# A change to a kernel

A Trainium2 kernel in raw Bass. Each change is traced through the code before it is run; then its result is given, and at the end why.

## The inputs

From the reference program:

~~~python
D_MODEL = 1024
BATCH = 1
SEQ = 512
DEPTH = 2
DEC_BATCH = 8
DEC_SEQ = 1
PAST_LEN = 4096
PAGE_SIZE = 128
N_MIXERS = 2
N_A_LAYERS = (DEPTH + 1) // 2
N_B_LAYERS = DEPTH // 2
D_CONV = D_MODEL
CONV_A_W = 3
D_RNN = D_MODEL
N_RG_BLOCKS = 8
RG_BLOCK = D_RNN // N_RG_BLOCKS
CONV_B_W = 4
RG_C = 8.0
N_GROUPS = 4
EXP_PER_GROUP = 8
N_EXPERTS = N_GROUPS * EXP_PER_GROUP
TOP_K = 2
D_EXPERT = 512
MOE_BLOCK = 128
ALPHA = (2.0 * DEPTH) ** 0.25
BETA = (8.0 * DEPTH) ** -0.25
LN_EPS = 1e-5
kernel_name = "hybrid_shortconv_rglru_hmoe_step"
~~~

The reference program's inputs, by name, type and shape:

~~~text
x_prompt: float32 [1, 512, 1024]
x_sample: float32 [8, 1, 1024]
state_conv_a: float32 [1, 8, 2, 1024]
state_conv_b: float32 [1, 8, 3, 1024]
state_h: float32 [1, 8, 1024]
a_w_in: float32 [1, 1024, 3072]
a_conv_w: float32 [1, 3, 1024]
a_w_out: float32 [1, 1024, 1024]
b_w_in: float32 [1, 1024, 2048]
b_conv_w: float32 [1, 4, 1024]
b_conv_b: float32 [1, 1024]
b_gate_a_w: float32 [1, 8, 128, 128]
b_gate_a_b: float32 [1, 1024]
b_gate_x_w: float32 [1, 8, 128, 128]
b_gate_x_b: float32 [1, 1024]
b_lambda: float32 [1, 1024]
b_w_out: float32 [1, 1024, 1024]
ln1_g: float32 [2, 1024]
ln1_b: float32 [2, 1024]
ln2_g: float32 [2, 1024]
ln2_b: float32 [2, 1024]
moe_w_group: float32 [2, 1024, 4]
moe_w_expert: float32 [2, 1024, 32]
moe_w_gate: float32 [2, 32, 1024, 512]
moe_w_up: float32 [2, 32, 1024, 512]
moe_w_down: float32 [2, 32, 512, 1024]
~~~

## The kernel

This version passes the check below. Parts that the changes do not touch are left out, as marked.

~~~python
from contextlib import ExitStack
import concourse.bass as bass
from concourse import mybir
F32 = mybir.dt.float32
BF16 = mybir.dt.bfloat16
I32 = mybir.dt.int32
ALU = mybir.AluOpType
ACT = mybir.ActivationFunctionType
AX = mybir.AxisListType.X
P = 128
D = 1024
KT = D // P
SEQ = 512
DEC = 8
T = SEQ + DEC
TT = 104
NT = T // TT
LAST = SEQ - (NT - 1) * TT
HALF = T // 2
DEPTH = 2
ALPHA = (2.0 * DEPTH) ** 0.25
# ... lines 22 to 25 left out
GROUPS = 4
EPG = 8
NE = GROUPS * EPG
TOPK = 2
FE = 512
# ... lines 31 to 37 stand in the diff
RING = 9
# ... lines 39 to 44 stand in the diff
R_WA = R_SA + DEC * (WA - 1)
R_SB = R_WA + WA
# ... lines 47 to 53 left out
R_B1 = R_G1 + DEPTH
R_G2 = R_B1 + DEPTH
R_B2 = R_G2 + DEPTH
NROW = R_B2 + DEPTH
U_IN = (KT, KT // 2 + 1)
U_OUT = 2
POS_IN = (0, U_IN[0] + U_OUT + 3 * NE)
POS_OUT = (POS_IN[0] + U_IN[0], POS_IN[1] + U_IN[1])
POS_EXP = (POS_OUT[0] + U_OUT, POS_OUT[1] + U_OUT)
UNROLL = 3
# ... lines 64 to 68 left out
NC = GROUPS + NE
TRIPS = (NE - HEAD - 1) // UNROLL
TAIL = range(HEAD + TRIPS * UNROLL, NE - 1)
END = NE - 1
def ring_slot(pos):
    return pos % RING
# ... lines 75 to 78 left out
        return 3
    return 2 if POS_IN[1] <= pos < POS_OUT[1] else 1
# ... lines 81 to 87 stand in the diff
        def sb(name, shape, dt=F32):
            return ctx.enter_context(nc.sbuf_tensor(name, shape, dt))
        def sem(name):
            return ctx.enter_context(nc.semaphore(name))
# ... lines 92 to 98 stand in the diff
        Bt = sb("Bt", [P, KT * T])
        C = sb("C", [P, 6 * D])
        feat = sb("feat", [P, KT, NROW])
        wr = sb("wr", [P, KT, NC + 2])
        wsq = sb("wsq", [P, NC + 2])
        gb = sb("gb", [P, 2 * DEPTH, KT])
        ident = sb("ident", [P, P])
        conv0 = sb("conv0", [P, DEPTH, KT, DEC])
        spx = sb("spx", [P, 6, KT])
# ... lines 108 to 114 stand in the diff
        rev = sb("rev", [TT, NE])
# ... lines 116 to 128 stand in the diff
        pad = C[:, 9 * T:10 * T + WB - 1]
        xk = [C[:TT, i * D:(i + 1) * D] for i in range(NT)]
        sq, sq_sum = C[:, T:2 * T], C[:, 0:T]
        wb = C[:, 2 * T:2 * T + KT * NC].rearrange("p (k c) -> p k c", k=KT)
        csum = C[:, 2 * T + KT * NC:2 * T + (KT + 2) * NC].rearrange("p (a c) -> p a c", a=2)
# ... lines 134 to 141 stand in the diff
            n = 1
            for s in shape[1:]:
                n *= s
            v = Bt[:shape[0], rt[0]:rt[0] + n]
            rt[0] += n
            if len(shape) == 3:
                v = v.rearrange("p (a b) -> p a b", a=shape[1])
            if len(shape) == 4:
                v = v.rearrange("p (a b c) -> p a b c", a=shape[1], b=shape[2])
            return v
# ... lines 152 to 161 stand in the diff
        cnt = route([TT, NE])
        nbl = route([TT, NE])
# ... lines 164 to 185 stand in the diff
        yo = [A[:, 3 * D + KT * ROWS:4 * D], Bt[:, 7 * 512:8 * 512], C[:, 5 * D + 512:6 * D]]
        x_in = sems("x_in", NT)
# ... lines 188 to 190 left out
        consts = sem("consts")
# ... lines 192 to 199 left out
        L = range(DEPTH)
# ... lines 201 to 253 left out
        idx_mm = sem("idx_mm")
        idx_ok = [sem(f"idx_ok{l}") for l in L]
        over_done = [sem(f"over_done{l}") for l in L]
        gath = [sem(f"gath{l}_{j}") for l in L for j in range(UNROLL)]
# ... lines 258 to 266 left out
        y_out = sems("y_out", UNROLL)
        v_cur = [sem(f"v_cur{l}") for l in L]
# ... lines 269 to 279 left out
        v_out = [sem(f"v_out{l}") for l in L]
        zero_ok = sem("zero_ok")
        zero_out = sem("zero_out")
        end_ok = sem("end_ok")
# ... lines 284 to 286 left out
        rows_in_sb = sems("rows_in_sb", NT)
# ... lines 288 to 301 left out
        def all_rows_out(engine, l):
            for j in range(UNROLL):
                engine.wait_ge(y_out[j], rows_target(l + 1, j, 0))
        block = ctx.enter_context(nc.Block())
        @block.sync
        def _(sp):
            def room(pos, off=0):
                if pos >= RING:
                    sp.wait_ge(freed, pos - RING + 1 + off)
            def expert(l, pos, e, off=0):
                for u, w in enumerate((gates, ups, downs)):
                    room(pos + u, off)
                    s = ring_slot(pos + u)
                    out = ring[:, s, :] if u < 2 else ring[:, s, :].rearrange("p (h n) -> p h n", h=2)
                    sp.dma_start(out, w[l][e]).then_inc(loaded[s], 16)
            def input_unit0(c):
                for j in range(3):
                    out = ring[:, ring_slot(c), :KT * 3 * P].rearrange("p (k j q) -> p k j q", k=KT, j=3)
                    sp.dma_start(out[:, :, j, :], w_in0[:, :, j, c, :]).then_inc(loaded[ring_slot(c)], 16)
            def rows_back(l):
# ... lines 322 to 328 stand in the diff
            def input_unit1(m):
                pos = POS_IN[1] + m
                room(pos)
                for j in range(2):
# ... lines 333 to 339 stand in the diff
            first_unit(1)
            first_unit(2)
            first_unit(0)
            for l in L:
# ... lines 344 to 346 left out
                else:
                    rows_back(0)
                    for m in range(KT // 2):
                        if m == KT // 2 - 1:
                            sp.wait_ge(sq2_ok, NT)
# ... lines 352 to 354 left out
                    for j, w in enumerate((w_ga, w_gx)):
                        out = ring[:, ring_slot(pos), j * D:(j + 1) * D].rearrange("p (n q) -> p n q", n=KT)
                        sp.dma_start(out, w).then_inc(loaded[ring_slot(pos)], 16)
                    router_weights(sp, 1)
                for u in range(U_OUT):
                    pos = POS_OUT[l] + u
                    room(pos)
                    out = ring[:, ring_slot(pos), :].rearrange("p (k n) -> p k n", k=KT // 2)
# ... lines 363 to 371 stand in the diff
                    expert(l, POS_EXP[l] + 3 * e, e)
                with sp.Fori(0, TRIPS) as i:
                    for j in range(UNROLL):
                        expert(l, POS_EXP[l] + 3 * (HEAD + j), i * UNROLL + (HEAD + j), i * (3 * UNROLL))
                for e in (*TAIL, END):
                    expert(l, POS_EXP[l] + 3 * e, e)
                sp.wait_ge(idx_ok[l], 2)
                n_over = sp.value_load(over_i[0:1, OVER:OVER + 1], min_val=0, max_val=OVER)
                with sp.If(n_over > 0):
                    sp.wait_ge(y_mm[l], END)
                    with sp.Fori(0, n_over) as o:
                        sp.wait_ge(v_y[l], o + 1)
                        e = sp.value_load(over_i[0:1, bass.ds(o, 1)], min_val=0, max_val=NE - 1)
                        for u, w in enumerate((gates, ups, downs)):
                            s = ring_slot(POS_EXP[l] + 3 * (END - 1) + u)
                            out = ring[:, s, :] if u < 2 else ring[:, s, :].rearrange("p (h n) -> p h n", h=2)
                            sp.dma_start(out, w[l][e]).then_inc(v_load[l], 16)
                    sp.wait_ge(over_done[l], 1)
# ... lines 390 to 392 left out
        def _(pool):
            n = [0]
            def step(ins):
                n[0] += 1
                ins.then_inc(pool_c, 1)
                pool.wait_ge(pool_c, n[0])
            step(pool.memset(ident[:, :], 0.0))
            step(pool.memset(before[:, :], 1.0))
            pool.affine_select(out=ident[:, :], in_=ident[:, :], compare_op=ALU.not_equal, fill=1.0,
                               base=0, pattern=[[-1, P]], channel_multiplier=1).then_inc(consts, 1)
            pool.affine_select(out=before[:, :], in_=before[:, :], compare_op=ALU.is_gt, fill=0.0,
                               base=0, pattern=[[1, TT]], channel_multiplier=-1).then_inc(consts, 1)
            pool.memset(zeros, 0.0).then_inc(zero_ok, 1)
            pool.memset(ones[:, :], 1.0).then_inc(consts, 1)
            pool.memset(half_neg[:, :], -0.5).then_inc(consts, 1)
            pool.memset(wr[:, :, NC:NC + 1], 1.0).then_inc(consts, 1)
# ... lines 409 to 416 stand in the diff
                      allow_small_or_imprecise_dtypes=True).then_inc(consts, 1)
            pool.iota(destid[:, :, :], pattern=[[2, TOPK], [4 * TT, NT]], base=-NODEST, channel_multiplier=4,
# ... lines 419 to 425 stand in the diff
                pool.wait_ge(x1_out, 16 * NT * (l + 1))
                pool.wait_ge(turned1, NT * (l + 1))
                pool.wait_ge(idx_ok[l], 1)
                def gather(e):
# ... lines 430 to 456 stand in the diff
                    def settle(j):
                        pool.tensor_tensor(unused[:, 2 * l + j:2 * l + j + 1], half_neg[:, :1], half_neg[:, :1],
# ... lines 459 to 477 stand in the diff
                    pool.wait_ge(var_ok, (l + 1) + l * NT + i + 1)
                    pool.tensor_tensor(stat[:, 3, i:i + 1], stat[:, 2, i:i + 1], half_neg[:, :1],
                                       ALU.pow).then_inc(rstd_ok, 1)
        @block.tensor
        def _(pe):
            def product(bank, lhs, rhs, first=False):
                for k in range(KT):
                    mm = pe.matmul(bank, lhs(k), rhs(k), start=(k == 0), stop=(k == KT - 1))
# ... lines 486 to 488 left out
            def first_turn(i):
                pe.wait_ge(x_in[i], 16 if i < NT - 1 else 32)
# ... lines 491 to 493 left out
                turn_tile(xtok[:, i, :], FIRST_BANK[i], 0, i).then_inc(setup_mm, 1)
            def turn_tile(x, bank0, q, i):
                xv = x.rearrange("r (k p) -> r k p", k=KT)
                for k in range(KT):
                    mm = pe.transpose(ps[:, bank0 + k // 4, (k % 4) * TT:(k % 4 + 1) * TT], xv[:, k, :],
                                      ident[:TT, :TT])
                return mm
            def warm(n):
                for _ in range(n):
                    pe.matmul(ps[:, 3, :P], ident[:, :], ident[:, :], start=True, stop=True)
            def conv_product(c, j, n, hf, first=False):
                s = ring_slot(c)
# ... lines 506 to 512 stand in the diff
            pe.wait_ge(setup_dve, NT)
            pe.wait_ge(setup_act, NT)
# ... lines 515 to 521 left out
            for r in range(KT):
                mm = pe.transpose(ps[:, 6 + r // 4, (r % 4) * NROW:(r % 4 + 1) * NROW], rowt[:, r * P:(r + 1) * P],
                                  ident[:NROW, :NROW])
# ... lines 525 to 547 left out
            EARLY = KT - 2
# ... lines 549 to 558 left out
            for l in L:
# ... lines 560 to 613 left out
                for u in range(U_OUT):
                    pe.wait_ge(loaded[ring_slot(POS_OUT[l] + u)], load_target(POS_OUT[l] + u))
# ... lines 616 to 626 left out
                for m in range(KT):
# ... lines 628 to 633 left out
                    done = ((EARLY, 0, 0), (KT - 1, KT - 1, KT - 1))[l]
                    out_part(l, m, done[m] if m < 3 else 0, KT).then_inc(out_mm, 1)
# ... lines 636 to 646 left out
                for i in range(NT):
                    pe.transpose(ps[:TT, 6, i * (NC + 2):(i + 1) * (NC + 2)], lT[:, i * TT:(i + 1) * TT],
                                 ident[:NC + 2, :NC + 2])
                pe.matmul(ps[:TT, 6, 200:200 + 2 * NC], wr[:, 0, NC:NC + 1].broadcast_to([P, TT]),
# ... lines 651 to 660 left out
                                   start=(j == 0), stop=(j == NT - 1))
                mm.then_inc(rank_mm, 1)
# ... lines 663 to 686 stand in the diff
                def project(u, slot, free, prior=True):
                    for k in range(KT):
                        for hf in range(2):
                            col = k * FE + hf * FH
                            mm = pe.matmul(ps[hf * ROWS:(hf + 1) * ROWS, 1, u * FH:(u + 1) * FH],
                                           xgT[:, k, :], ring[:, slot, col:col + FH],
# ... lines 693 to 696 left out
                spare = [ring_slot(POS_EXP[l] + 3 * (END - 1) + u) for u in range(3)]
                def spread_norm(g, b):
                    for r, bank in ((g, (6, 7)), (b, (3, 5))):
                        for k in range(KT):
                            mm = pe.matmul(ps[:TT, bank[k // 4], (k % 4) * P:(k % 4 + 1) * P],
                                           feat[:, k, r:r + 1].broadcast_to([P, TT]), ident[:, :], start=True, stop=True)
                        mm.then_inc(bc_mm, 1)
                def turn_hidden(done, free=False):
# ... lines 705 to 709 left out
                    mm.then_inc(done, 1)
                def down(slot, done):
                    for m in range(FT):
                        at = (m % 2) * P + (m // 2) * ROWS
# ... lines 714 to 717 left out
                    mm.then_inc(done, 1)
                def expert(e, e0, trip=0, more=True, first=False):
# ... lines 720 to 722 left out
                    pe.wait_ge(loaded[slots[0]], load_target(pos) + trip * 16)
                    project(0, slots[0], True, prior=not first)
                    pe.wait_ge(loaded[slots[1]], load_target(pos + 1) + trip * 16)
                    b = (e0 + 1) % UNROLL
                    if more:
                        pe.wait_ge(gath[UNROLL * l + b], 16 * ((e0 + 1) // UNROLL + 1) + trip * 16)
# ... lines 729 to 735 left out
                    pe.wait_ge(loaded[slots[2]], load_target(pos + 2) + trip * 16)
# ... lines 737 to 739 left out
                def turn_end():
                    pe.wait_ge(end_ok, l + 1)
# ... lines 742 to 747 left out
                pe.wait_ge(gath[UNROLL * l], 16)
# ... lines 749 to 763 left out
                pe.wait_ge(idx_ok[l], 2)
                n_over = pe.value_load(over_i[0:1, OVER:OVER + 1], min_val=0, max_val=OVER)
                with pe.If(n_over > 0):
                    pe.wait_ge(y_act[l], END)
# ... lines 768 to 783 left out
                pe.wait_ge(gath[UNROLL * l + END % UNROLL], 16 * (END // UNROLL + 1))
# ... lines 785 to 813 left out
        def _(act):
            n = [0]
            def step(ins):
                n[0] += 1
                ins.then_inc(act_c, 1)
                act.wait_ge(act_c, n[0])
# ... lines 820 to 826 stand in the diff
            rows_in(R_SB, DEC * 3, a["state_conv_b"][0].rearrange("b w d -> (b w) d"))
            rows_in(R_H, DEC, a["state_h"][0])
# ... lines 829 to 831 left out
            rows_in(R_G1, DEPTH, a["ln1_g"])
            rows_in(R_B1, DEPTH, a["ln1_b"])
            rows_in(R_G2, DEPTH, a["ln2_g"])
            rows_in(R_B2, DEPTH, a["ln2_b"])
# ... lines 836 to 838 left out
            for n_, i in enumerate(FIRST_ORDER):
                act.wait_ge(setup_mm, n_ + 1)
# ... lines 841 to 855 left out
            for l in L:
# ... lines 857 to 886 left out
                def norm_rows(q, scale):
                    for v, (out, bank) in enumerate(((gain, (6, 7)), (shift, (3, 5)))):
                        act.wait_ge(bc_mm, 2 * q + v + 1)
                        for h in range(2):
                            ins = act.activation(out[:, h * 512:(h + 1) * 512], ps[:TT, bank[h], :], ACT.Copy, scale=scale)
                    ins.then_inc(bc_ok, 1)
# ... lines 893 to 898 left out
                act.wait_ge(h_done[l], KT)
                for m in range(3):
# ... lines 901 to 907 stand in the diff
                if l == 0:
                    act.dma_start(na_p[0, 0], new_rows[0:2]).then_inc(state_out, 16)
# ... lines 910 to 920 left out
                for i in range(NT):
# ... lines 922 to 925 left out
                    act.dma_start(x1_dram[l][i * TT:(i + 1) * TT, :], xk[i]).then_inc(x1_out, 16)
                act.wait_ge(gsh_ok, l + 1)
                act.activation(gex, gsh, ACT.Exp).then_inc(gex_ok, 1)
# ... lines 929 to 931 left out
                def expert(e, e0, trip=0):
                    act.wait_ge(gu_mm[l], e + 1)
                    act.wait_ge(hid_ok[l], e)
                    act.activation(gated, ps[:, 1, :FH], ACT.Silu).then_inc(silu_ok[l], 1)
# ... lines 936 to 942 stand in the diff
                    if e == 1:
                        act.wait_ge(end_ok, l + 1)
                        norm_rows(l, ALPHA)
                with act.Fori(0, TRIPS) as i:
                    for j in range(UNROLL):
                        expert(i * UNROLL + (HEAD + j), HEAD + j, i)
                for e in TAIL:
                    expert(e, e)
                    if l == 1 and e == TAIL[0]:
                        norm_rows(DEPTH, 1.0)
                act.wait_ge(idx_ok[l], 2)
                n_over = act.value_load(over_i[0:1, OVER:OVER + 1], min_val=0, max_val=OVER)
                with act.If(n_over > 0):
                    all_rows_out(act, l)
                    with act.Fori(0, n_over) as o:
                        act.wait_ge(v_gu[l], o + 1)
# ... lines 959 to 965 stand in the diff
                    act.wait_ge(mean_ok, NT * l + i + 1)
                    act.activation(picks[l][i][:, 0, :], xk[i], ACT.Square, bias=stat[:, 5, i:i + 1], scale=1.0 / 32,
# ... lines 968 to 979 left out
                def result(i):
                    rows = prompt_rows(i)
                    act.wait_ge(x_done2, i + 1)
                    act.dma_start(y_prompt[0, i * TT:i * TT + rows, :], xk[i][:rows]).then_inc(final_out, 16)
                    if rows < TT:
                        act.dma_start(y_sample[:, 0, :], xk[i][rows:]).then_inc(final_out, 16)
# ... lines 986 to 999 left out
        def _(dve):
            n = [0]
            def step(ins):
                n[0] += 1
                ins.then_inc(dve_c, 1)
                dve.wait_ge(dve_c, n[0])
# ... lines 1006 to 1011 stand in the diff
                                ps[:, FIRST_BANK[i], :4 * TT].rearrange("p (k t) -> p k t", k=4)).then_inc(setup_dve, 1)
# ... lines 1013 to 1017 left out
            step(tsc(spx[:, 3, :], lam, -1.0, ALU.mult))
# ... lines 1019 to 1021 left out
            step(tsc(s2, u, 2.0, ALU.add))
# ... lines 1023 to 1025 left out
            step(tsc(y, s2, 1.0 / 17, ALU.mult))
# ... lines 1027 to 1031 left out
            tsc(y, y, -RG_C, ALU.mult).then_inc(lam_ok, 1)
# ... lines 1033 to 1069 left out
            for l in L:
# ... lines 1071 to 1121 left out
                for m in range(KT):
                    dve.wait_ge(out_mm, KT * l + m + 1)
                    stt(halves(xT[:, m, :]), halves(xT[:, m, :]), ALPHA, banks(PAIR[m]), ALU.mult, ALU.add).then_inc(zT_done, 1)
                    if m == 0:
                        dve.wait_ge(wr_in, 32 * (l + 1))
                        dve.wait_ge(gb_in, 16 * 2 * DEPTH)
                        tt(wb, wr[:, :, :NC], feat[:, :, R_B1 + l].unsqueeze(2).broadcast_to([P, KT, NC]), ALU.mult)
                        tt(wr[:, :, :NC], wr[:, :, :NC], feat[:, :, R_G1 + l].unsqueeze(2).broadcast_to([P, KT, NC]),
# ... lines 1130 to 1134 left out
                        add_square(m - 1)
                add_square(KT - 1)
# ... lines 1137 to 1143 stand in the diff
                    return ps[:TT, 6, 200 + c * NC:200 + (c + 1) * NC].unsqueeze(1).broadcast_to([TT, NT, NC])
                raw = ps[:TT, 6, :NT * (NC + 2)].rearrange("p (i c) -> p i c", i=NT)
                step(tsc(stat[:, 0, :], raw[:, :, NC], 1.0 / D, ALU.mult))
                step(tt(stat[:, 1, :], stat[:, 0, :], stat[:, 0, :], ALU.mult))
                step(stt(stat[:, 2, :], raw[:, :, NC + 1], 1.0 / D, stat[:, 1, :], ALU.mult, ALU.subtract))
                tsc(stat[:, 2, :], stat[:, 2, :], 0.0, ALU.max, LN_EPS, ALU.add).then_inc(var_ok, 1)
# ... lines 1150 to 1157 left out
                def v10(k):
                    return s10[:, k, :]
                def over(v, n_):
                    return v.unsqueeze(2).broadcast_to([TT, NT, n_])
                def over10(v, n_):
                    return v.unsqueeze(2).broadcast_to([TT, TOPK * NT, n_])
# ... lines 1164 to 1175 left out
                for k in range(TOPK):
                    step(dve.tensor_reduce(v5(4 + k), elm, AX, ALU.max))
                    step(tt(key, elm, over(v5(4 + k), NE), ALU.is_equal))
                    step(tt(key, key, ranks(NE), ALU.mult))
                    step(dve.tensor_reduce(s10[:, 0, k * NT:(k + 1) * NT], key, AX, ALU.max))
# ... lines 1181 to 1184 left out
                for k in range(TOPK):
                    step(tt(ohtok[:, k], oh[:, k], over(tokid[:, :], NE), ALU.mult))
                tt(v5(7), v5(5), v5(4), ALU.subtract).then_inc(d_ok, 1)
                tt(gsh, gl, over(v5(0), GROUPS), ALU.subtract).then_inc(gsh_ok, 1)
                dve.wait_ge(rank_mm, l + 1)
                ranked = ps[:TT, 7, :NT * NE].unsqueeze(1).broadcast_to([TT, TOPK, NT * NE])
# ... lines 1191 to 1204 stand in the diff
                dve.wait_ge(gex_ok, l + 1)
                step(dve.tensor_reduce(v5(2), gex, AX, ALU.add))
                step(dve.reciprocal(v5(3), v5(2)))
                dve.wait_ge(e_ok, l + 1)
                step(tsc(v5(9), v5(8), 1.0, ALU.add))
# ... lines 1210 to 1212 left out
                step(tt(v10(11), by_expert(oh)[:, :, END], wts[:, :], ALU.mult))
                step(dve.tensor_tensor_scan(cum, wr[:TT, 0, NC:NC + 1].broadcast_to([TT, NE]), nbl, 0.0, ALU.mult, ALU.add))
                step(tt(start, cum, nbl, ALU.subtract))
                step(tt(pv, by_expert(oh), start.unsqueeze(1).broadcast_to([TT, TOPK * NT, NE]), ALU.mult))
                step(dve.tensor_reduce(v10(2), pv, AX, ALU.add))
                step(tt(cmpq, over10(v10(1), MAXQ), thr[:, :].unsqueeze(1).broadcast_to([TT, TOPK * NT, MAXQ]),
                        ALU.is_ge))
                step(dve.tensor_reduce(v10(3), cmpq, AX, ALU.add))
                def overflow():
                    step(stt(v10(4), v10(3), -float(CAP), v10(1), ALU.mult, ALU.add))
                    step(tsc(v10(5), v10(0), -1.0, ALU.mult, float(NE), ALU.add))
                    step(tsc(v10(6), v10(3), 1.0, ALU.is_ge))
                    step(stt(v10(7), v10(2), float(NE - 1), v10(3), ALU.add, ALU.add))
# ... lines 1226 to 1232 stand in the diff
                    for k in range(TOPK):
                        b = slice(k * NT, (k + 1) * NT)
                        tt(blkdest[:, b, :], blkhot[:, b, :], over(destid[:, k, :], OVER), ALU.mult)
                        ins = tt(blkhot[:, b, :], blkhot[:, b, :], over(tokid[:, :], OVER), ALU.mult)
                    ins.then_inc(hot_ok, 1)
                    step(tt(ovcmp, cum[0:1, :].unsqueeze(1).broadcast_to([1, OVER, NE]),
# ... lines 1239 to 1248 stand in the diff
                def turned_rows(done, half, ready, v):
                    dve.wait_ge(done, v)
                    tt(xgT, ps[:, 0, :KT * ROWS].rearrange("p (k t) -> p k t", k=KT),
                       gb[:, 2 * l, :].unsqueeze(2).broadcast_to([P, KT, ROWS]), ALU.mult).then_inc(half, 1)
                    dve.wait_ge(half, v)
                    tt(xgT, xgT, gb[:, 2 * l + 1, :].unsqueeze(2).broadcast_to([P, KT, ROWS]), ALU.add).then_inc(ready, 1)
                def hidden(ready):
                    tt(gated, gated, ps[:, 1, FH:2 * FH], ALU.mult).then_inc(ready, 1)
                def turned_hidden(ready):
                    dve.tensor_copy(hidT, ps[:, 4, :FT * ROWS]).then_inc(ready, 1)
# ... lines 1259 to 1265 left out
                        turned_rows(t_mm[l], g_mul[l], t_sb[l], e + 2)
                def residual(i):
# ... lines 1268 to 1279 stand in the diff
                    dve.tensor_copy(endT[:, 4 * TT:], ps[:, 7, :TT]).then_inc(endT_ok, 1)
                turned_rows(t_mm[l], g_mul[l], t_sb[l], 1)
                overflow()
                for e in range(HEAD):
# ... lines 1284 to 1288 left out
                    if e == 2:
                        dve.wait_ge(bc_ok, l + 1)
                        dve.wait_ge(x1_out, 16 * NT * (l + 1))
                        for i in range(NT):
                            ins = residual(i)
                        ins.then_inc(scaled, 1)
                with dve.Fori(0, TRIPS) as i:
                    for j in range(UNROLL):
                        expert(i * UNROLL + (HEAD + j))
                for e in TAIL:
                    expert(e, more=(e < END - 1))
                n_over = dve.value_load(over_i[0:1, OVER:OVER + 1], min_val=0, max_val=OVER)
                with dve.If(n_over > 0):
                    dve.wait_ge(y_mm[l], END)
                    with dve.Fori(0, n_over) as o:
                        turned_rows(v_tmm[l], v_mul[l], v_tsb[l], o + 1)
                        dve.wait_ge(v_silu[l], o + 1)
# ... lines 1306 to 1312 stand in the diff
                expert(END, more=False)
                n2 = l + 1 + l * NT
                def first_choice(i):
                    dve.wait_ge(rows_in_sb[i], 16 * (l + 1))
                    step(stt(xk[i], picks[l][i][:, 0, :], wts[:, i:i + 1], xk[i], ALU.mult, ALU.add))
                def second_choice(i):
                    step(stt(xk[i], picks[l][i][:, 1, :], wts[:, NT + i:NT + i + 1], xk[i], ALU.mult, ALU.add))
                def last_expert(i):
# ... lines 1321 to 1323 left out
                    tsc(st(1, i), st(0, i), -1.0 / D, ALU.mult)
                    tsc(st(5, i), st(0, i), -1.0 / (32 * D), ALU.mult).then_inc(mean_ok, 1)
                def variance(i):
                    dve.wait_ge(sq2_ok, NT * l + i + 1)
                    tsc(st(2, i), st(6, i), LN_EPS, ALU.add).then_inc(var_ok, 1)
# ... lines 1329 to 1337 left out
                def deviation(i):
                    if i == 0:
                        dve.wait_ge(bc_ok, DEPTH + 1)
                    dve.wait_ge(mean_ok, NT * l + i + 1)
                    stt(picks[l][i][:, 1, :], xk[i], st(1, i), gain, ALU.add, ALU.mult).then_inc(dev_ok, 1)
                def affine(i):
                    dve.wait_ge(rstd_ok, n2 + i + 1)
                    dve.wait_ge(dev_ok, i + 1)
                    stt(xk[i], picks[l][i][:, 1, :], st(3, i), shift, ALU.mult, ALU.add).then_inc(x_done2, 1)
# ... lines 1347 to 1379 left out
~~~

## The check

Each version is built for the chip and then run in the instruction-level simulator with its race detector on. The run must end, and the outputs must be finite and agree with the reference within bounds. A version can fail by a data race, a semaphore race, a deadlock, NaN or inf, wrong values, a read of memory that it has not written, or a refusal by the build. The simulator fills memory that was never written with NaN and refuses most reads of bytes that still belong to an earlier tile. The race detector takes semaphore waits and drains, with what follows from them, as order. Queue order serves between TensorE's matmuls and transposes, except in the row-tile case below; on another engine it does not order a compute instruction's write after an earlier compute instruction's read, whatever the distance. It also counts as data races, when nothing orders them, two engines on one PSUM bank and 32-partition quadrant, reads included; two matmuls from different row tiles of one tiling mode into one bank and quadrant; and two Pool instructions in which different Q7 cores both read or both write the same 16 partitions, the cores being counted from each operand's start partition. A wait on an engine's compute instruction covers its earlier compute instructions. Most reads of SBUF or PSUM bytes last written under another tensor's name are refused, padding included.

## Change 1, to the kernel above

~~~diff
--- before.py
+++ after.py
@@ -31,7 +31,8 @@
 FT = FE // P
 FH = FE // 2
 ROWS = 64
-CAP = 48
+CAP = ROWS
+Q = ROWS // 2
 OVER = T * TOPK // CAP
 NBLK = NE + OVER
 MAXQ = -(-T // CAP) - 1
@@ -39,6 +40,7 @@
 SLOT = KT * FE
 BIG = 1.0e30
 NOROW = 4096
+CONSTS = 17
 NODEST = 8192
 WA, WB = 3, 4
 R_SA = 0
@@ -81,7 +83,7 @@
 def load_target(pos):
     return sum(16 * unit_dmas(p) for p in range(pos % RING, pos + 1, RING))
 def rows_target(l, j, n):
-    return 32 * (l * len(range(j, END, UNROLL)) + n)
+    return 16 * (l * len(range(j, END, UNROLL)) + n)
 def build(nc, a, outs):
     y_prompt, y_sample, na_p, na_s, nb_p, nb_s, nh_p, nh_s = outs
     with ExitStack() as ctx:
@@ -92,7 +94,7 @@
         def sems(name, n):
             return [sem(f"{name}{i}") for i in range(n)]
         x1_dram = [nc.dram_tensor(f"x1_{l}", [T, D], F32).ap() for l in range(DEPTH)]
-        rows_dram = nc.dram_tensor("yrows", [T, TOPK, D], F32).ap()
+        rows_dram = nc.dram_tensor("yrows", [T + P - TT, TOPK, D], F32).ap()
         half_rows = rows_dram.rearrange("t k (h n) -> (t k h) n", h=2)
         ring = sb("ring", [P, RING, SLOT])
         A = sb("A", [P, KT * T])
@@ -108,7 +110,8 @@
         new_cols = sb("new_cols", [P, KT, 20])
         before = sb("before", [TT, TT], BF16)
         ones = sb("ones", [TT, TT], BF16)
-        iota = sb("iota", [TT, max(CAP, NBLK)])
+        iota = sb("iota", [TT, NBLK])
+        slotno = sb("slotno", [TT, ROWS], BF16)
         thr = sb("thr", [TT, MAXQ])
         tokid = sb("tokid", [TT, NT])
         destid = sb("destid", [TT, TOPK, NT])
@@ -116,13 +119,15 @@
         unused = sb("unused", [TT, 2 * DEPTH])
         half_neg = sb("half_neg", [TT, NT])
         wts = sb("wts", [TT, TOPK * NT])
-        idx = sb("idx", [CAP, NBLK], I32)
-        cur = sb("cur", [CAP, 3], I32)
+        idx = sb("idx", [P, NBLK], I32)
+        cur = sb("cur", [P, 2], I32)
+        dest_base = sb("dest_base", [P, 1])
         over_i = sb("over_i", [1, OVER + 1], I32)
         stat = sb("stat", [TT, 8, NT])
         ps = ctx.enter_context(nc.psum_tensor("ps", [P, 8, 512], F32))
         xT = A[:, :].rearrange("p (k t) -> p k t", k=KT)
         hT = Bt[:, :].rearrange("p (k t) -> p k t", k=KT)
+        xfull = C[:, 0:NT * D].rearrange("p (i d) -> p i d", i=NT)
         xtok = C[:TT, 0:NT * D].rearrange("p (i d) -> p i d", i=NT)
         rowt = Bt[:NROW, 0:D]
         tmp = [C[:, i * T:(i + 1) * T] for i in range(9)]
@@ -134,8 +139,9 @@
         lT = C[:NC + 2, 3 * T:4 * T]
         new_rows = C[:20, 5 * D:6 * D]
         gain, shift = Bt[:TT, 0:D], Bt[:TT, D:2 * D]
-        picks = [[ring[:TT, ring_slot(POS_EXP[l] + 3 * (END - 1) + i // 2), (i % 2) * 2 * D:(i % 2 + 1) * 2 * D]
-                  .rearrange("t (k d) -> t k d", k=TOPK) for i in range(NT)] for l in range(DEPTH)]
+        pick_rows = [[ring[:, ring_slot(POS_EXP[l] + 3 * (END - 1) + i // 2), (i % 2) * 2 * D:(i % 2 + 1) * 2 * D]
+                      .rearrange("t (k d) -> t k d", k=TOPK) for i in range(NT)] for l in range(DEPTH)]
+        picks = [[r[:TT] for r in rows] for rows in pick_rows]
         zeros = C[:TT, 5 * D + 256:5 * D + 768]
         rt = [0]
         def route(shape):
@@ -152,10 +158,10 @@
         lg = route([TT, NT, NC])
         gl, el = lg[:, :, :GROUPS], lg[:, :, GROUPS:]
         gsh = route([TT, NT, GROUPS])
-        gex = route([TT, NT, GROUPS])
         ohg = route([TT, NT, GROUPS])
         elm = route([TT, NT, NE])
         key = route([TT, NT, NE])
+        gex = key[:, :, :GROUPS]
         oh = route([TT, TOPK, NT, NE])
         s5 = route([TT, 16, NT])
         ohtok = route([TT, TOPK, NT, NE])
@@ -164,22 +170,23 @@
         cum = route([TT, NE])
         start = route([TT, NE])
         s10 = route([TT, 12, TOPK * NT])
-        cmpq = route([TT, TOPK * NT, MAXQ])
         rowhot = route([TT, TOPK * NT, CAP])
         rowover = route([TT, TOPK * NT, CAP])
         blkhot = route([TT, TOPK * NT, OVER])
         big8 = route([TT, NE, MAXQ])
         prod = route([TT, TOPK, NT * NE])
         ohdest = ohtok
+        cmpq = big8.rearrange("p a b -> p (a b)")[:, :TOPK * NT * MAXQ].rearrange("p (c q) -> p c q", q=MAXQ)
         hotend = prod.rearrange("p k n -> p (k n)").rearrange("p (i s) -> p i s", i=NT)
         endT = Bt[:, 2 * D:2 * D + T]
         blkdest = big8.rearrange("p a b -> p (a b)")[:, :TOPK * NT * OVER].rearrange("p (c o) -> p c o", o=OVER)
         lgm = rowover.rearrange("p a b -> p (a b)")[:, :NT * NC].rearrange("p (i c) -> p i c", i=NT)
         ovcmp = Bt[0:1, 0:OVER * NE].rearrange("p (a b) -> p a b", a=OVER)
         picked = sb("picked", [TT, NT, NE], BF16)
-        dest = Bt[:CAP, rt[0]:rt[0] + 2 * NBLK].bitcast(I32).rearrange("p (h b) -> p h b", h=2)
-        assert rt[0] + 2 * NBLK <= 7 * 512, rt[0]
-        xg = [A[:ROWS, i * D:(i + 1) * D] for i in range(UNROLL)]
+        dest = Bt[:, rt[0]:rt[0] + NBLK].bitcast(I32)
+        assert rt[0] + NBLK <= 7 * 512, rt[0]
+        xg = [A[:, i * D:(i + 1) * D] for i in range(UNROLL)]
+        placed = ident[:, :].rearrange("p (h u q) -> p h u q", h=2, u=2)[:, :, 0, :]
         xgT = A[:, 3 * D:3 * D + KT * ROWS].rearrange("p (k t) -> p k t", k=KT)
         gated = C[:, 5 * D:5 * D + FH]
         hidT = C[:, 5 * D + FH:5 * D + FH + FT * ROWS]
@@ -322,7 +329,7 @@
                 all_rows_out(sp, l)
                 sp.wait_ge(scaled, l + 1)
                 for i in range(NT):
-                    sp.dma_start(picks[l][i], rows_dram[i * TT:(i + 1) * TT]).then_inc(rows_in_sb[i], 16)
+                    sp.dma_start(pick_rows[l][i], rows_dram[i * TT:i * TT + P]).then_inc(rows_in_sb[i], 16)
             def first_unit(j):
                 out = ring[:, 0, :KT * 3 * P].rearrange("p (k j q) -> p k j q", k=KT, j=3)
                 sp.dma_start(out[:, :, j, :], w_in0[:, :, j, 0, :]).then_inc(first_in[2 - j] if j else loaded[0], 16)
@@ -333,7 +340,7 @@
                     out = ring[:, ring_slot(pos), :].rearrange("p (k j q) -> p k j q", k=KT, j=2)
                     sp.dma_start(out[:, :, j, :], w_in1[:, :, j, m, :]).then_inc(loaded[ring_slot(pos)], 16)
             def prompt_in(i):
-                sp.dma_start(xtok[:, i, :], a["x_prompt"][0, i * TT:(i + 1) * TT, :]).then_inc(x_in[i], 16)
+                sp.dma_start(xfull[:, i, :], a["x_prompt"][0, i * TT:i * TT + P, :]).then_inc(x_in[i], 16)
             prompt_in(0)
             prompt_in(1)
             sp.dma_start(xtok[:LAST, NT - 1, :], a["x_prompt"][0, SEQ - LAST:, :]).then_inc(x_in[NT - 1], 16)
@@ -363,9 +370,10 @@
                     sp.dma_start(out, w_out[l][:, u * KT // 2:(u + 1) * KT // 2, :]).then_inc(loaded[ring_slot(pos)], 16)
                 if l == 0:
                     sp.wait_ge(zero_ok, 1)
-                    for i in range(NT):
-                        sp.dma_start(rows_dram[i * TT:(i + 1) * TT].rearrange("t k (h n) -> t (k h) n", h=2),
-                                     zeros.unsqueeze(1).broadcast_to([TT, 2 * TOPK, 512])).then_inc(zero_out, 16)
+                    for i in range(NT + 1):
+                        n_ = TT if i < NT else P - TT
+                        sp.dma_start(rows_dram[i * TT:i * TT + n_].rearrange("t k (h n) -> t (k h) n", h=2),
+                                     zeros[:n_].unsqueeze(1).broadcast_to([n_, 2 * TOPK, 512])).then_inc(zero_out, 16)
                     sp.dma_start(na_s[0, :, 0, :], a["state_conv_a"][0, :, 1, :]).then_inc(state_out, 16)
                     sp.dma_start(nb_s[0, :, 0:2, :], a["state_conv_b"][0, :, 1:3, :]).then_inc(state_out, 16)
                 for e in range(HEAD):
@@ -409,8 +417,11 @@
             pool.memset(wr[:, :, NC + 1:], 0.0).then_inc(consts, 1)
             pool.memset(wsq[:, :NC + 1], 0.0).then_inc(consts, 1)
             pool.memset(wsq[:, NC + 1:], 1.0).then_inc(consts, 1)
-            pool.iota(iota[:, :], pattern=[[1, max(CAP, NBLK)]], base=0, channel_multiplier=0,
+            pool.iota(iota[:, :], pattern=[[1, NBLK]], base=0, channel_multiplier=0,
                       allow_small_or_imprecise_dtypes=True).then_inc(consts, 1)
+            pool.iota(slotno[:, :], pattern=[[1, 2], [2, 8], [16, 4]], base=0, channel_multiplier=0,
+                      allow_small_or_imprecise_dtypes=True).then_inc(consts, 1)
+            pool.memset(idx[:, :], NOROW).then_inc(consts, 1)
             pool.iota(thr[:, :], pattern=[[CAP, MAXQ]], base=CAP, channel_multiplier=0,
                       allow_small_or_imprecise_dtypes=True).then_inc(consts, 1)
             pool.iota(tokid[:, :], pattern=[[TT, NT]], base=-NOROW, channel_multiplier=1,
@@ -419,7 +430,7 @@
                       allow_small_or_imprecise_dtypes=True).then_inc(consts, 1)
             pool.iota(rev[:, :], pattern=[[-1, NE]], base=NE, channel_multiplier=0,
                       allow_small_or_imprecise_dtypes=True).then_inc(consts, 1)
-            pool.wait_ge(consts, 13)
+            pool.wait_ge(consts, CONSTS)
             for l in L:
                 pool.wait_ge(var_ok, l + 1 + l * NT)
                 pool.tensor_tensor(stat[:, 3, :], stat[:, 2, :], half_neg[:, :], ALU.pow).then_inc(rstd_ok, 1)
@@ -430,27 +441,25 @@
                     if e >= UNROLL:
                         pool.wait_ge(t_mm[l], e - UNROLL + 1)
                     pool.indirect_dma_start(
-                        out=xg[e % UNROLL][:CAP], out_offset=None, in_=x1_dram[l],
+                        out=xg[e % UNROLL], out_offset=None, in_=x1_dram[l],
                         in_offset=bass.IndirectOffsetOnAxis(ap=idx[:, e:e + 1], axis=0),
                         bounds_check=T - 1, oob_is_err=False,
                     ).then_inc(gath[UNROLL * l + e % UNROLL], 16)
                 def scatter(rows, where, done):
-                    for nh in range(2):
-                        pool.indirect_dma_start(
-                            out=half_rows, out_offset=bass.IndirectOffsetOnAxis(ap=where(nh), axis=0),
-                            in_=rows[nh * ROWS:nh * ROWS + CAP, :], in_offset=None,
-                            bounds_check=2 * TOPK * T - 1, oob_is_err=False,
-                        ).then_inc(done, 16)
+                    pool.indirect_dma_start(
+                        out=half_rows, out_offset=bass.IndirectOffsetOnAxis(ap=where, axis=0),
+                        in_=rows, in_offset=None, bounds_check=2 * TOPK * T - 1, oob_is_err=False,
+                    ).then_inc(done, 16)
                 for e in range(END + UNROLL + 1):
                     if e < NE:
                         gather(e)
                     if e == UNROLL + 1:
                         pool.wait_ge(idx_ok[l], 2)
-                        pool.wait_ge(zero_out, 16 * NT)
+                        pool.wait_ge(zero_out, 16 * (NT + 1))
                     if e > UNROLL:
                         d = e - UNROLL - 1
                         pool.wait_ge(y_act[l], d + 1)
-                        scatter(yo[d % UNROLL], lambda nh: dest[:, nh, d:d + 1], y_out[d % UNROLL])
+                        scatter(yo[d % UNROLL], dest[:, d:d + 1], y_out[d % UNROLL])
                 n_over = pool.value_load(over_i[0:1, OVER:OVER + 1], min_val=0, max_val=OVER)
                 with pool.If(n_over > 0):
                     pool.wait_ge(t_mm[l], END)
@@ -459,19 +468,18 @@
                                            ALU.mult).then_inc(v_cur[l], 1)
                     with pool.Fori(0, n_over) as o:
                         pool.tensor_copy(cur[:, 0:1], idx[:, bass.ds(o + NE, 1)]).then_inc(v_cur[l], 1)
-                        pool.tensor_copy(cur[:, 1:2], dest[:, 0, bass.ds(o + NE, 1)]).then_inc(v_cur[l], 1)
-                        pool.tensor_copy(cur[:, 2:3], dest[:, 1, bass.ds(o + NE, 1)]).then_inc(v_cur[l], 1)
-                        pool.wait_ge(v_cur[l], o * 5 + 3)
+                        pool.tensor_copy(cur[:, 1:2], dest[:, bass.ds(o + NE, 1)]).then_inc(v_cur[l], 1)
+                        pool.wait_ge(v_cur[l], o * 4 + 2)
                         settle(0)
                         pool.indirect_dma_start(
-                            out=xg[0][:CAP], out_offset=None, in_=x1_dram[l],
+                            out=xg[0], out_offset=None, in_=x1_dram[l],
                             in_offset=bass.IndirectOffsetOnAxis(ap=cur[:, 0:1], axis=0),
                             bounds_check=T - 1, oob_is_err=False,
                         ).then_inc(v_gath[l], 16)
                         pool.wait_ge(v_ya[l], o + 1)
                         settle(1)
-                        scatter(yo[0], lambda nh: cur[:, 1 + nh:2 + nh], v_out[l])
-                        pool.wait_ge(v_out[l], o * 32 + 32)
+                        scatter(yo[0], cur[:, 1:2], v_out[l])
+                        pool.wait_ge(v_out[l], o * 16 + 16)
                     pool.wait_ge(over_done[l], 1)
                 pool.nop()
                 for i in range(NT):
@@ -506,7 +514,7 @@
                 return product(ps[:, 2 * (n % 4) + hf, :HALF],
                                lambda k: ring[:, s, (k * 3 + j) * P:(k * 3 + j + 1) * P],
                                lambda k: xT[:, k, hf * HALF:(hf + 1) * HALF], first=first)
-            pe.wait_ge(consts, 13)
+            pe.wait_ge(consts, CONSTS)
             warm(WARM)
             for i in FIRST_ORDER:
                 first_turn(i)
@@ -663,24 +671,28 @@
                 pe.wait_ge(hot_ok, 3 * l + 1)
                 pe.wait_ge(xn_done, 2 * NT * l + NT)
                 for c in range(TOPK * NT):
-                    mm = pe.matmul(ps[:CAP, 5, :NE], rowhot[:, c, :], ohtok[:, c // NT, c % NT, :],
-                                   start=(c == 0), stop=(c == TOPK * NT - 1))
+                    for h in range(2):
+                        mm = pe.matmul(ps[h * ROWS:h * ROWS + Q, 5, :NE], rowhot[:, c, h * Q:(h + 1) * Q],
+                                       ohtok[:, c // NT, c % NT, :], start=(c == 0), stop=(c == TOPK * NT - 1))
                 mm.then_inc(idx_mm, 1)
                 def overflow_rows():
-                    def sums(at, n_, lhs, rhs):
+                    def sums(at, n_, hot, width, rhs):
                         for c in range(TOPK * NT):
-                            mm = pe.matmul(ps[:CAP, 5, at:at + n_], lhs[:, c, :], rhs(c),
-                                           start=(c == 0), stop=(c == TOPK * NT - 1))
+                            for h in range(2):
+                                cols = slice(h * Q, (h + 1) * Q) if width == Q else slice(0, ROWS)
+                                mm = pe.matmul(ps[h * ROWS:h * ROWS + width, 5, at:at + n_], hot[:, c, cols], rhs(c),
+                                               start=(c == 0), stop=(c == TOPK * NT - 1))
                         return mm
                     pe.wait_ge(hot_ok, 3 * l + 2)
-                    sums(64, NE, rowhot, lambda c: ohdest[:, c // NT, c % NT, :]).then_inc(idx_mm, 1)
+                    sums(64, NE, rowhot, ROWS, lambda c: ohdest[:, c // NT, c % NT, :]).then_inc(idx_mm, 1)
                     pe.wait_ge(hot_ok, 3 * l + 3)
-                    sums(128, OVER, rowover, lambda c: blkhot[:, c, :])
-                    sums(192, OVER, rowover, lambda c: blkdest[:, c, :]).then_inc(idx_mm, 1)
+                    sums(128, OVER, rowover, Q, lambda c: blkhot[:, c, :])
+                    sums(192, OVER, rowover, ROWS, lambda c: blkdest[:, c, :]).then_inc(idx_mm, 1)
                 def turn_rows(x, done, free=False):
                     xv = x.rearrange("r (p k) -> r k p", k=KT)
                     for k in range(KT):
-                        mm = pe.transpose(ps[:, 0, k * ROWS:(k + 1) * ROWS], xv[:, k, :], ident[:ROWS, :ROWS])
+                        mm = pe.matmul(ps[:, 0, k * ROWS:(k + 1) * ROWS].rearrange("p (h q) -> p h q", h=2), xv[:, k, :],
+                                       placed, start=True, stop=True)
                         if free and k == 0:
                             mm.then_inc(freed, 1)
                     mm.then_inc(done, 1)
@@ -820,7 +832,7 @@
             def rows_in(r, k, src):
                 act.dma_start(rowt[r:r + k, :], src).then_inc(row_in, 16)
             for i in (2, 3):
-                act.dma_start(xtok[:, i, :], a["x_prompt"][0, i * TT:(i + 1) * TT, :]).then_inc(x_in[i], 16)
+                act.dma_start(xfull[:, i, :], a["x_prompt"][0, i * TT:i * TT + P, :]).then_inc(x_in[i], 16)
             act.dma_start(xtok[LAST:TT, NT - 1, :], a["x_sample"][:, 0, :]).then_inc(x_in[NT - 1], 16)
             rows_in(R_SA, DEC * 2, a["state_conv_a"][0].rearrange("b w d -> (b w) d"))
             rows_in(R_WA, WA, a["a_conv_w"][0])
@@ -901,7 +913,7 @@
                     square(m)
                 act.wait_ge(st_mm, l + 1)
                 if l == 0:
-                    act.wait_ge(zero_out, 16 * NT)
+                    act.wait_ge(zero_out, 16 * (NT + 1))
                 act.activation(new_rows[:n_new].rearrange("r (a b) -> r a b", a=2), ps[:n_new, 0:2, :],
                                ACT.Copy).then_inc(st_sb, 1)
                 act.wait_ge(st_sb, l + 1)
@@ -936,7 +948,7 @@
                     act.wait_ge(y_mm[l], e + 1)
                     j = e0 % UNROLL
                     if e0 >= UNROLL:
-                        act.wait_ge(y_out[j], rows_target(l, j, e0 // UNROLL) + trip * 32)
+                        act.wait_ge(y_out[j], rows_target(l, j, e0 // UNROLL) + trip * 16)
                     act.activation(yo[j], ps[:, 2, :], ACT.Copy).then_inc(y_act[l], 1)
                 for e in range(HEAD):
                     expert(e, e)
@@ -959,7 +971,7 @@
                         act.activation(gated, ps[:, 1, :FH], ACT.Silu).then_inc(v_silu[l], 1)
                         act.wait_ge(v_y[l], o + 2)
                         act.activation(yo[0], ps[:, 2, :], ACT.Copy).then_inc(v_ya[l], 1)
-                        act.wait_ge(v_out[l], o * 32 + 32)
+                        act.wait_ge(v_out[l], o * 16 + 16)
                 act.nop()
                 expert(END, END)
                 def spread(i):
@@ -1006,6 +1018,8 @@
             def tsc(out, x, s1, op, s2=None, op1=None):
                 return dve.tensor_scalar(out, x, s1, s2, op, op1) if op1 else dve.tensor_scalar(out, x, s1, None, op)
             tt, stt = dve.tensor_tensor, dve.scalar_tensor_tensor
+            for nh in range(2):
+                dve.memset(dest_base[nh * ROWS:(nh + 1) * ROWS, :], float(NODEST + nh)).then_inc(consts, 1)
             for n_, i in enumerate(FIRST_ORDER):
                 dve.wait_ge(setup_mm, n_ + 1)
                 dve.tensor_copy(xT[:, 0:4, i * TT:(i + 1) * TT],
@@ -1137,7 +1151,7 @@
                 dve.wait_ge(lt_mm, l + 1)
                 dve.tensor_copy(lT[:, :HALF], ps[:NC + 2, 6, :HALF]).then_inc(lt_dve, 1)
                 dve.wait_ge(logit_mm, l + 1)
-                dve.wait_ge(consts, 13)
+                dve.wait_ge(consts, CONSTS)
                 def by_token(v):
                     return v.unsqueeze(2).broadcast_to([TT, NT, NC])
                 def by_logit(c):
@@ -1191,14 +1205,17 @@
                 step(tt(prod, oh.rearrange("p k i e -> p k (i e)"), ranked, ALU.mult))
                 pv = prod.rearrange("p k (i e) -> p (k i) e", e=NE)
                 step(dve.tensor_reduce(v10(1), pv, AX, ALU.add))
-                tt(rowhot, over10(v10(1), CAP), iota[:, :CAP].unsqueeze(1).broadcast_to([TT, TOPK * NT, CAP]),
+                tt(rowhot, over10(v10(1), ROWS), slotno[:, :].unsqueeze(1).broadcast_to([TT, TOPK * NT, ROWS]),
                    ALU.is_equal).then_inc(hot_ok, 1)
                 step(dve.tensor_copy(cnt, ps[:TT, 7, NT * NE:(NT + 1) * NE]))
                 step(tt(big8, cnt.unsqueeze(2).broadcast_to([TT, NE, MAXQ]),
                         thr[:, :].unsqueeze(1).broadcast_to([TT, NE, MAXQ]), ALU.is_gt))
                 step(dve.tensor_reduce(nbl, big8, AX, ALU.add))
                 dve.wait_ge(idx_mm, 3 * l + 1)
-                tsc(idx[:, :NE], ps[:CAP, 5, :NE], float(NOROW), ALU.add).then_inc(idx_ok[l], 1)
+                for h in range(2):
+                    b = slice(h * ROWS, h * ROWS + Q)
+                    ins = tsc(idx[b, :NE], ps[b, 5, :NE], float(NOROW), ALU.add)
+                ins.then_inc(idx_ok[l], 1)
                 for k in range(TOPK):
                     ins = tt(ohdest[:, k], oh[:, k], over(destid[:, k, :], NE), ALU.mult)
                 ins.then_inc(hot_ok, 1)
@@ -1226,7 +1243,7 @@
                     step(tt(v10(7), v10(7), v10(5), ALU.subtract))
                     step(tt(v10(7), v10(7), v10(6), ALU.mult))
                     step(tt(v10(7), v10(7), v10(5), ALU.add))
-                    step(tt(rowover, over10(v10(4), CAP), iota[:, :CAP].unsqueeze(1).broadcast_to([TT, TOPK * NT, CAP]),
+                    step(tt(rowover, over10(v10(4), ROWS), slotno[:, :].unsqueeze(1).broadcast_to([TT, TOPK * NT, ROWS]),
                             ALU.is_equal))
                     step(tt(blkhot, over10(v10(7), OVER),
                             iota[:, NE:NBLK].unsqueeze(1).broadcast_to([TT, TOPK * NT, OVER]), ALU.is_equal))
@@ -1239,10 +1256,11 @@
                             iota[0:1, :OVER].unsqueeze(2).broadcast_to([1, OVER, NE]), ALU.is_le))
                     step(dve.tensor_reduce(s10[0:1, 8:12, :].rearrange("p a b -> p (a b)")[:, :OVER], ovcmp, AX, ALU.add))
                     dve.wait_ge(idx_mm, 3 * l + 3)
-                    tsc(idx[:, NE:], ps[:CAP, 5, 128:128 + OVER], float(NOROW), ALU.add)
-                    for nh in range(2):
-                        tsc(dest[:, nh, :NE], ps[:CAP, 5, 64:64 + NE], float(NODEST + nh), ALU.add)
-                        tsc(dest[:, nh, NE:], ps[:CAP, 5, 192:192 + OVER], float(NODEST + nh), ALU.add)
+                    for h in range(2):
+                        b = slice(h * ROWS, h * ROWS + Q)
+                        tsc(idx[b, NE:], ps[b, 5, 128:128 + OVER], float(NOROW), ALU.add)
+                    tsc(dest[:, :NE], ps[:, 5, 64:64 + NE], dest_base[:, 0:1], ALU.add)
+                    tsc(dest[:, NE:], ps[:, 5, 192:192 + OVER], dest_base[:, 0:1], ALU.add)
                     dve.tensor_copy(over_i[:, OVER:], cum[0:1, NE - 1:])
                     tsc(over_i[:, :OVER], s10[0:1, 8:12, :].rearrange("p a b -> p (a b)")[:, :OVER], float(NE - 1),
                         ALU.min).then_inc(idx_ok[l], 1)
@@ -1268,12 +1286,11 @@
                     step(tt(xk[i], xk[i], gain, ALU.mult))
                     return tt(xk[i], xk[i], shift, ALU.add)
                 def end_rows():
-                    step(tt(rowhot, rowhot, over10(v10(11), CAP), ALU.mult))
+                    step(tt(rowhot, rowhot, over10(v10(11), ROWS), ALU.mult))
                     step(tsc(v10(5), v10(6), -1.0, ALU.mult, 1.0, ALU.add))
                     step(tt(v10(4), v10(11), v10(5), ALU.mult))
                     tt(wts[:, :], wts[:, :], v10(4), ALU.subtract)
-                    dve.memset(hotend[:, :, CAP:], 0.0)
-                    tt(hotend[:, :, :CAP], rowhot[:, :NT, :], rowhot[:, NT:, :], ALU.add).then_inc(end_ok, 1)
+                    tt(hotend, rowhot[:, :NT, :], rowhot[:, NT:, :], ALU.add).then_inc(end_ok, 1)
                 def end_turned():
                     dve.wait_ge(end_mm, l + 1)
                     dve.tensor_copy(endT[:, :4 * TT], ps[:, 6, :4 * TT])
@@ -1306,7 +1323,7 @@
                         hidden(v_hid[l])
                         dve.wait_ge(v_hmm[l], o + 1)
                         turned_hidden(v_hsb[l])
-                        dve.wait_ge(v_out[l], o * 32 + 32)
+                        dve.wait_ge(v_out[l], o * 16 + 16)
                     dve.memset(stat[:, 7, :], 0.0).then_inc(over_done[l], 1)
                 dve.nop()
                 turned_rows(t_mm[l], g_mul[l], t_sb[l], NE)
~~~

### Trace

**Step 1. The hunks, in order.**
- `CAP = ROWS`, `Q = ROWS // 2`: CAP goes from 48 to 64, so OVER = 1040//64 = 16 (was 21), NBLK = 48, MAXQ = 9-1 = 8.
- `CONSTS = 17`.
- `rows_target` uses 16 per scatter; semaphores `y_out`.
- `rows_dram` has 544 tokens.
- `iota` shrinks to NBLK; new `slotno` (bf16), `dest_base`; `idx` and `cur` take 128 partitions; `xfull` views C.
- `pick_rows` is 128 partitions of `ring`, and `picks` its first 104.
- Route area in Bt: `gex` aliases `key`, `cmpq` aliases `big8`, `dest` is [128, 48], `xg` is 128 partitions of A, `placed` views `ident`.
- SP: 128-row `rows_back`, 128-row `prompt_in`, six zero DMAs.
- Pool: new iota and memset, one scatter per block, `cur` of two columns, `v_cur` by 4, `v_out` by 16.
- PE: split index matmuls in bank 5, `turn_rows` by matmul in bank 0.
- ACT and DVE: matching counts, `slotno` comparisons, split `idx` writes, `dest_base`, no `hotend` memset.

**Step 2. Does `consts` reach 17?** The old total was 13. Added are the `slotno` iota (1), `pool.memset(idx[:, :], NOROW)` (1) and two `dest_base` memsets on DVE. That makes 17. The DVE memsets stand before DVE's first wait, so no cycle forms. The three printed waits all ask for the full 17, so no partial mix can meet them.

**Step 3. Input loads.** `prompt_in(i)` reads rows 104i to 104i+128. The largest, i=3 on ACT, ends at 440 of 512. Destinations are C columns iD to (i+1)D, so no two loads overlap. `zeros` starts at 5D+256, outside. Each is still one DMA, and `pe.wait_ge(x_in[i], 16 if i < NT - 1 else 32)` waits for all of it. Partitions 104–127 are extra bytes of a DMA already waited for.

**Step 4. Zero fill and rows read back.** Trips i=0..4 clear 104 tokens each; i=5 clears 520..543 with `zeros[:24]`. `zero_out` ends at 96, and Pool and ACT both wait `16 * (NT + 1)` = 96. `rows_back` at i=4 reads 416..544, the last 24 being zeros. Is that read ordered after the sixth DMA? SP waits on `y_out`, and Pool issued every scatter after its 96 wait, so yes. The ring slots for l=0 are positions 100..102, slots 1, 2, 3. The next loads are positions 106..110, slots 7, 8, 0, 1, 2; the one into slot 1 has m=3, exactly where `sp.wait_ge(sq2_ok, NT)` stands.

**Step 5. Route offsets in Bt.** Ends of each: lg 180, gsh 200, ohg 220, elm 380, key 540, oh 860, s5 940, ohtok 1260, cnt 1292, nbl 1324, cum 1356, start 1388, s10 1508, rowhot 2148, rowover 2788, blkhot 2948, big8 3204, prod 3524, dest 3572. The assert allows 3584.

Does `endT` (2048..2568, all partitions) or `gain`/`shift` (0..2048) hit something live? They cover rowhot and part of rowover. ACT writes after `end_ok`, whose instruction is the last printed reader of rowhot. PE's reads of rowhot and rowover end before `idx_mm` 3l+3, which `overflow()` waits for earlier. `hotend` (prod) and `dest` lie above 2568.

**Step 6. New aliases.** ACT writes `gex` after `gsh_ok`; the printed `key` accesses stand before that DVE instruction, and a wait on it covers them. Lines 1181–1184 and 1210–1212 are left out; no printed line touches `key` between the Exp and `gex_ok`. `cmpq` needs 80 of big8's 256 elements; big8's reader is `step(dve.tensor_reduce(nbl, big8, ...))`, which waits. `blkdest` (160) follows `step(dve.tensor_reduce(v10(3), cmpq, ...))`, also waited.

**Step 7. Slot order.** `slotno[32a+4b+c]` = a+2b+16c with a<2, b<8, c<4: each of 0..63 once, exact in bf16. Column j of `rowhot` is then row j. The index matmul puts columns 32h..32h+31 on partitions 64h..64h+31. `placed` takes ident columns 64h+q with q<32, so `turn_rows` puts gathered partition 64h+q at column 32h+q = j. The destination sums use all 64 columns for both h, so partition 64·nh+j holds the destination of row j, plus `dest_base` 8192+nh. That is the layout the old scatter read, `rows[nh * ROWS:...]`. The orders agree, and `hotend` uses the same columns.

**Step 8. Bank 5 groups.** At c=0 both h start: h=0 clears quadrant 0, h=1 clears quadrant 2 (or 0–1 and 2–3 with width 64). The Trainium skill's PSUM page clears bits per bank and quadrant, so the interleaved groups do not erase one another. All contract over the same 104 rows, so there is one row tile. DVE reads `idx` after `idx_mm` 3l+1; PE's next write into bank 5 waits for `hot_ok` 3l+2, issued after those reads. `dest` reads all 128 partitions, all written by the width-64 sums.

**Step 9. Unfilled rows.** `idx` partitions 32–63 and 96–127 hold 4096 in columns NE.. and below, from the memset; the gather skips them as above T-1. They keep old xT values in A, the same tensor. Could 0 × stale give NaN? xT covers all partitions with finite data. The matmul's operands are fp32, K=128, M=128, N=64, and output [128, 2, 32] matches `placed`.
Do gathers now overwrite partitions 64–127 of A too early? `turned1` and `t_mm[l]` cover whole-partition readers.

**Step 10. Scatter counts.** One scatter adds 16. ACT for e0=3, j=0, l=0 waits 16·1; trip i adds 16i; layer 1 adds 16 per block in `range(j, END, 3)`. These match. Unmatched destinations 8192 and 8193 exceed 2079 and are skipped.
Overflow: two copies and two settles give 4 per trip; the wait `o * 4 + 2` matches trips 0 (2) and 1 (6). `v_out` waits of 16o+16 agree on Pool, ACT and DVE. PE's overflow lines 768–783 are left out.

**Step 11. Capacity arithmetic.** thr = 64..512. A count of 520 exceeds all 8, giving 8 extra blocks, so MAXQ suffices. Total extra blocks cannot exceed 16 = OVER. The overflow list uses 16 entries of `s10[0:1, 8:12]`, rows 8 and 9, leaving `v10(11)` untouched.

**Step 12. Space and operands.** Changed SBUF tensors go from 564 to 624 bytes per partition, a growth of 60. The printed tensors come near 208 KiB, but NROW rests on lines 47–53, left out, so the total cannot be formed. `dest_base[:, 0:1]` is a [P, 1] fp32 scalar beside a PSUM input, legal on the Vector engine per the Trainium skill's VectorE page. The 3-dim iota pattern into a flat 64-column output has the right count; the Trainium skill does not say more.

**Step 13. Weighing.** No fault was found. The riskiest new access is the 128-partition gather with `turn_rows` reading skipped rows; the pre-filled `idx`, finite A and the zero rows of `placed` close it. Remaining doubt lies in SBUF space and unseen lines. The forecast is that the version will pass.

Verdict before the run: it passes the check (chance of passing: 82 in 100).

### Result

The version passed the check. It also gave the right result on a Trainium2 chip.

## Why change 1 passed

A near version failed with a data race:

~~~text
RaceCondition: Serialization hazard (Pool instruction with Q7 core 4 writing SBUF partitions 64-79 then Pool instruction with Q7 core 0 writing SBUF partitions 64-79): the earlier instruction is Pool instruction #19 and engine Pool is only synchronized with Pool instructions through #6 when the current instruction issues; two Q7 cores both reading, or both writing, the same 16 SBUF partitions at the same time can corrupt data and hang the Pool engine (seen on trn2 hardware). Make the Pool engine wait for the earlier instruction's completion before it issues the current one.
Earlier instruction:
[cut]
~~~

From that version to this one:

~~~diff
--- before.py
+++ after.py
@@ -423,6 +423,4 @@
                       allow_small_or_imprecise_dtypes=True).then_inc(consts, 1)
             pool.memset(idx[:, :], NOROW).then_inc(consts, 1)
-            for nh in range(2):
-                pool.memset(dest_base[nh * ROWS:(nh + 1) * ROWS, :], float(NODEST + nh)).then_inc(consts, 1)
             pool.iota(thr[:, :], pattern=[[CAP, MAXQ]], base=CAP, channel_multiplier=0,
                       allow_small_or_imprecise_dtypes=True).then_inc(consts, 1)
@@ -1021,4 +1019,6 @@
                 return dve.tensor_scalar(out, x, s1, s2, op, op1) if op1 else dve.tensor_scalar(out, x, s1, None, op)
             tt, stt = dve.tensor_tensor, dve.scalar_tensor_tensor
+            for nh in range(2):
+                dve.memset(dest_base[nh * ROWS:(nh + 1) * ROWS, :], float(NODEST + nh)).then_inc(consts, 1)
             for n_, i in enumerate(FIRST_ORDER):
                 dve.wait_ge(setup_mm, n_ + 1)
~~~

The place where it could most easily have broken is the new `dest_base` tensor, whose halves start at partitions 0 and 64. In a Pool compute instruction the Q7 cores are counted from the operand's start partition. A Pool write of `dest_base[64:128]` therefore puts core 0 on partitions 64-79, where a write starting at partition 0 and reaching that far uses core 4.

The message of the near version says this: core 4 writing 64-79, then core 0 writing 64-79, with Pool synchronised only through #6 and the earlier instruction being #19. The second is the `nh = 1` memset, the only differing line with that start. The first is likely `pool.memset(idx[:, :], NOROW)` or another full-height write, since the cut message names no tensor. Different tensors do not help: the rule is about the 16 partitions. The rule comes from the message and the check; the Trainium skill's GPSIMD page adds that consecutive Pool instructions are no barrier between cores.

Here `dve.memset(dest_base[nh * ROWS:(nh + 1) * ROWS, :], float(NODEST + nh)).then_inc(consts, 1)` moves the write to the Vector engine. The printed Pool compute operands all start at partition 0, so a core keeps its own partitions. `consts` still reaches 17: 13 old, two on Pool, two on DVE.

The trace in hindsight. The forecast was right, but the trace never tested the Pool core hazard that sank the near version. Step 2 met `dest_base` and only counted increments and looked for a cycle; step 12 checked it as a scalar operand. Step 13 named the 128-partition gather as riskiest instead. Steps 7 to 10, on slot order, bank 5, skipped rows and scatter counts, carried the verdict.

Recounted: `dest` ends at 3572 of 3584, the changed SBUF tensors grow by 60 bytes, from 564 to 624, and `OVER` is 16.

Steps 6, 10 and 12 noted left-out lines; step 9 leaned on `turned1`, whose increment is not printed. The pass settles the SBUF space doubt.

To carry over. When a change adds a Pool write to a tensor slice that starts at a partition other than 0, count the Q7 cores from that start and check that a Pool wait or an explicit drain orders it with any other Pool write, earlier or later, in which another core writes those 16 partitions.
